# A change to a kernel

A Trainium2 kernel in raw Bass for eight cores. Each change is traced through the code before it is run; then its result is given, and at the end why.

## The inputs

From the reference program:

~~~python
D_MODEL = 1024
BATCH = 1
SEQ = 16384
DEPTH = 1
DEC_BATCH = 2
DEC_SEQ = 8192
PAST_LEN = 128
N_GROUPS = 3
WINDOWS = (128, 512, 2048)
DILATIONS = (1, 4, 16)
HEADS_PER_GROUP = 8
HEAD_DIM = 64
ATTN_WIDTH = HEADS_PER_GROUP * HEAD_DIM
QKV_WIDTH = N_GROUPS * ATTN_WIDTH
CONV_WIDTH = 512
CONV_K = 3
N_BRANCH = 2
IN_WIDTH = 3 * QKV_WIDTH + ATTN_WIDTH + 4 * CONV_WIDTH + N_BRANCH * D_MODEL
RMS_EPS = 1e-6
NEG_BIG = -1e30
kernel_name = "hybrid_dilated_attn_shortconv_encoder"
def setup_inputs(seed: int = 0) -> dict:
    key = jax.random.key(seed)
    ks = jax.random.split(key, 10)
    f32 = jnp.float32
    x_prompt = jax.random.normal(ks[0], (BATCH, SEQ, D_MODEL), f32)
    x_sample = jax.random.normal(ks[1], (DEC_BATCH, DEC_SEQ, D_MODEL), f32)
    norm_g = 1.0 + 0.02 * jax.random.normal(ks[2], (DEPTH, D_MODEL), f32)
    w_in = jax.random.normal(ks[3], (DEPTH, D_MODEL, IN_WIDTH), f32) * D_MODEL ** -0.5
    b_gate = 0.01 * jax.random.normal(ks[4], (DEPTH, N_BRANCH * D_MODEL), f32)
    conv_w = jax.random.normal(ks[5], (DEPTH, CONV_K, CONV_WIDTH), f32) * CONV_K ** -0.5
    w_attn_out = jax.random.normal(ks[6], (DEPTH, ATTN_WIDTH, D_MODEL), f32) * ATTN_WIDTH ** -0.5
    w_conv_out = jax.random.normal(ks[7], (DEPTH, CONV_WIDTH, D_MODEL), f32) * CONV_WIDTH ** -0.5
    w_o = jax.random.normal(ks[8], (DEPTH, D_MODEL, D_MODEL), f32) * D_MODEL ** -0.5
    final_g = 1.0 + 0.02 * jax.random.normal(ks[9], (D_MODEL,), f32)
    return {"x_prompt": x_prompt, "x_sample": x_sample, "norm_g": norm_g, "w_in": w_in,
            "b_gate": b_gate, "conv_w": conv_w, "w_attn_out": w_attn_out,
            "w_conv_out": w_conv_out, "w_o": w_o, "final_g": final_g}
~~~

## The kernel

This version passes the check below. Parts that the changes do not touch are left out, as marked.

~~~python
import contextlib
import dataclasses
import typing
import numpy as np
import ml_dtypes
import concourse.bass as bass
import concourse.mybir as mybir
from concourse.bass_utils import run_bass_kernel_spmd
F32 = mybir.dt.float32
BF16 = mybir.dt.bfloat16
AF = mybir.ActivationFunctionType
ALU = mybir.AluOpType
# ... lines 13 to 17 left out
NOWN = 2048
WIN = 4096
XROWS = 6144
NI = XROWS // 16
EPS = 1e-6
DIL = (1, 4, 16)
VB_T = 192
# ... lines 25 to 28 left out
UNITS = [(0, 0), (0, 1), (0, 2)] + [(hp, g) for hp in (1, 2, 3) for g in (2, 0, 1)]
FIRST_CONV = (1, 0)
# ... lines 31 to 47 left out
        for t, base in enumerate((-64, 64)):
# ... lines 49 to 64 left out
    def __init__(self, sem, by=1):
        self.sem, self.by, self.n = sem, by, 0
        self.now, self.last = {}, None
    def up(self, *keys):
        self.n += self.by
        for k in keys:
            assert k not in self.now, k
            self.now[k] = self.n
        return self.sem, self.by
    def at(self, *key):
        if self.last is None:
            return self.sem, 0
        return self.sem, self.last[key]
    def counted(self):
        self.last, self.now, self.n = self.now, {}, 0
# ... lines 80 to 88 left out
    def ap(self, col, dims, p0=0, npart=128):
        key = (col, tuple(map(tuple, dims)), p0, npart)
        if key not in self.memo:
            self.memo[key] = bass.AP(self.t, self.off + p0 * self.ps + col, [[self.ps, npart]] + [list(d) for d in dims])
        return self.memo[key]
    def cols(self, c0, n, p0=0, npart=128):
        return self.ap(c0, [[1, n]], p0, npart)
# ... lines 96 to 122 left out
def build_program():
# ... lines 124 to 134 left out
    with contextlib.ExitStack() as es:
        def sb(name, shape, dt):
            return es.enter_context(nc.sbuf_tensor(name, shape, dt))
        def signal(name, by=1):
            return Signal(es.enter_context(nc.semaphore(name)), by)
        YB = 119 * 1024
        hnT_t = sb("hnT", [128, 8 * WIN], BF16)
        wbf_t = sb("wbf", [128, 8 * 1024], BF16)
        et_t = sb("et", [128, 2 * 1536], BF16)
        Y_t = sb("Y", [128, YB // 2], BF16)
        cf_t = sb("cf", [128, 64], F32)
        stat_t = sb("stat", [128, 32], F32)
# ... lines 147 to 150 left out
        ps_t = es.enter_context(nc.psum_tensor("ps", [128, 4096], F32))
        hnT, wbf, etv, cf, stat = (Buf(t[:]) for t in (hnT_t, wbf_t, et_t, cf_t, stat_t))
        cbf, patt, ex, ue = (Buf(t[:]) for t in (cbf_t, patt_t, ex_t, ue_t))
        ident = cbf.cols(384, 128)
        def yb(kb, nbytes, dt):
            lo = int(kb * 1024)
            assert lo % 32 == 0 and lo + nbytes <= YB, (kb, nbytes)
            a = Y_t[:, lo // 2:(lo + nbytes) // 2]
            return Buf(a.bitcast(F32) if dt == F32 else a)
        bankv = [Buf(ps_t[:, 512 * b:512 * (b + 1)]) for b in range(8)]
        bankb = [Buf(ps_t[:, 512 * b:512 * (b + 1)].bitcast(BF16)) for b in range(8)]
        bank2 = [Buf(ps_t[:, 512 * b:512 * (b + 2)]) for b in range(7)]
        gattn = yb(0, 16384, BF16)
        gconv = yb(16, 16384, BF16)
# ... lines 165 to 168 left out
        accV = yb(80, 16384, F32)
# ... lines 170 to 182 stand in the diff
        woV = yb(72, 16384, BF16)
# ... lines 184 to 186 left out
        XN = {k: yb(k, 2048, BF16) for k in (24, 26, 30, 80, 82, 84, 86)}
        jk0, jk1, jk3 = yb(28, 2048, BF16), yb(116, 2048, BF16), yb(20, 2048, BF16)
        fgV = [yb(112, 4096, F32), yb(16, 4096, F32)]
        xt3 = [(104, 108, 0, 4, 8, 12, 16, 64, 68), (104, 0, 4, 8, 12, 24, 28)]
        grow, one, idle = yb(96, 4096, F32), yb(100, 512, F32), yb(100.5, 1024, BF16)
        g_in, ones = grow.cols(0, 1024, 0, 1), one.cols(0, 128, 0, 1)
        filled, fence = signal("bank_filled"), signal("first_row_tiles_done")
        act_freed, dve_freed = signal("bank_freed_by_act"), signal("bank_freed_by_dve")
        act_made, dve_made, pool_made = signal("made_by_act"), signal("made_by_dve"), signal("made_by_pool")
        w_in = [signal("weights_in%d" % i, 16) for i in range(8)]
        x_in = {k: signal("x_in%d" % k, 16) for k in XT}
        y_out = [{k: signal("y_out%d_%d" % (h, k), 16) for k in xt3[h]} for h in range(2)]
# ... lines 199 to 202 left out
        vt_turned, carried = signal("values_turned", 16), signal("edges_carried", 16)
        kept = [signal("edges_kept%d" % i, 16) for i in range(2)]
        gb1_in, wo_in = signal("norm_vector_again_in", 16), signal("output_weights_in", 16)
# ... lines 206 to 231 left out
        def unit_group(h, u):
            return 24 * h + u + (h == 0 and u > 0)
# ... lines 234 to 263 left out
        def step(kind, **k):
            steps.append(Step(kind, **k))
            return steps[-1]
        def bank(by, among=None):
            b = among if isinstance(among, int) else min(among or ring["r"], key=lambda x: (ring["at"][x], x))
            ring["i"] += 1
            ring["at"][b] = ring["i"]
            turn_of[b] += 1
            freer[b, turn_of[b]] = by
            return b, turn_of[b]
        def wload(k, js=None, behind=None):
            js = [j for j in (range(4) if js is None else js) if k < 48 and j < len(blocks[k])]
            for j in js:
                s = place(k, j)
                loads_of_place[s] += 1
                load_of[k, j] = (s, loads_of_place[s])
                step("wload", name=(s, loads_of_place[s]), c=blocks[k][j] // 128, x=behind)
        used = set()
        def weights(k, js, banks):
            out = []
            for j in js:
                s, n = load_of[k, j]
                out.append((s, n, (s, n) not in used))
                used.add((s, n))
                last_of_load[s, n] = banks[-1]
            return tuple(out)
        def proj(name, k, j, parts, copies, by="act", among=None, **kw):
# ... lines 291 to 426 left out
        tiles = []
        used_xt, used_xn = {}, {}
        def tile(loads, places, xt, xn, by="dve"):
# ... lines 430 to 438 left out
        own_tiles = [tile([(R16[p] * NI + 64, [(1, 128)], 0, 128)], [(p * 256 + 64, [[1, 128]], 0, [[1, 128]])],
                          XT0[p % 7], XN0[p % 3], "act" if p in (4, 8, 11) else "dve") for p in range(16)]
        near = [span(j, (48, 192), 16, (12, 20, 4, 8)[j], XN0[(16 + j) % 3], "act") for j in range(4)]
        beside = tile([((own0(1) + 128), [(1, 1)], 0, 1)], [], 12, XN0[20 % 3])
        XT0H = (20, 4, 8, 12, 104, 108)
        far = [span(c, i0s, n, XT0H[i % 6], XN0[(21 + i) % 3], "act" if i % 2 else "dve") for i, (c, i0s, n) in enumerate(
            (c, i0s, n) for c in range(4) for i0s, n in (((0,), 32), ((32, 208), 16), ((224,), 32)))]
# ... lines 446 to 455 left out
        def normed(t, kind="norm"):
            step(kind, x=t)
            if t.i in next_in and next_in[t.i].i < 21:
                step("load", x=next_in[t.i])
# ... lines 460 to 485 stand in the diff
        QKV = {"v": (2, vtV, 64, "act"), "k": (1, ktV[0], 64, "dve"), "q": (0, qtV[0], 0, "act")}
        qkv_bank = {}
        def qkv_block(what, p):
            j, buf, c0, by = QKV[what]
            c, x = p // 4, p % 4
            if x == 0:
                qkv_bank[what] = bank(by)
            by_blocks((what, 0, 0, c), 0, j, c, qkv_bank[what],
                      lambda bv: [(buf.ap(c0 + 16 * c, [[4, 4], [64, 32], [1, 4]]), bv.ap(*I4))], by=by, only=(x,))
# ... lines 495 to 500 left out
        step("warm", c=4)
# ... lines 502 to 529 stand in the diff
        def conv_blocks(c, between):
            bs = [conv_bank(j) for j in range(4)]
# ... lines 532 to 547 stand in the diff
            qkv_block("v", 4 + x)
# ... lines 549 to 554 left out
        def own_qkv(what, c):
            j, buf, c0, by = QKV[what]
# ... lines 557 to 603 stand in the diff
        late_fin = []
        def attention_block(h, u, c, last=None):
# ... lines 606 to 617 left out
        def fin_gate(h, k, hp, cc, th):
            bs = (bank("dve"),)
            w = weights(k, (3,), bs)
            step("gate", h=h, hp=hp, c=cc, banks=bs, weights=w, x=th, products=lambda banks: [
# ... lines 622 to 632 stand in the diff
            pending.setdefault((h, u), []).extend(steps[a:])
        pending[0, 0] = [s for s in steps if s.kind in ("proj", "values_turn") and s.ends]
# ... lines 635 to 640 stand in the diff
                k2 = unit_group(h, u + 2) if u < 11 else conv_group(h, FIRST_CONV[h]) + 1
                if gi == 1 and h * 4 + hp + 1 < 8:
                    step("score_factors", c=h * 4 + hp + 1)
                nxt = []
# ... lines 645 to 651 stand in the diff
                        nxt = held + nxt
                per = -(-len(nxt) // 4) if u < 11 else 1
                if gi == 2 and u < 11:
# ... lines 655 to 665 stand in the diff
                        fin_gate(h, k, fhp, cc, thV[cc % 2])
                        fin_rest(h, fhp, cc, thV[cc % 2])
                    if (h, u, c) == (0, 0, 2):
                        for t in far[:6]:
                            step("load", x=t)
# ... lines 671 to 691 stand in the diff
                            step("ones", h=h, u=u + 1, x=done)
                            step("edge_masks", h=h, u=u + 1, x=done)
                        for un, f in nxt[:per]:
# ... lines 695 to 705 stand in the diff
            w = FIRST_CONV[h]
            ring["r"] = tuple(range(8))
            for ct in range(w, 4):
                if (h, ct) == (0, 3):
                    step("norm_vector_again")
# ... lines 711 to 725 stand in the diff
                    step("final_norm_vector", h=0)
                if dt_ in (5, 6):
                    step("output_weights", h=h, c=dt_ - 5)
                if dt_ == 6:
# ... lines 730 to 763 stand in the diff
            if 3 <= n < 19:
                step("square", x=later[n - 3])
                step("root", x=later[n - 3])
            if 4 <= n < 20:
                step("norm", x=later[n - 4])
                step("turn_later", x=later[n - 4])
        def out_tile(h, p, b0):
            return step("out", h=h, c=p, banks=tuple(bank("dve", b) for b in b0))
        for h in range(NHALF):
# ... lines 773 to 776 left out
            if h == 0:
                ring["r"] = (0, 1, 4, 5)
                wload(24 + 1)
                for c in range(4):
# ... lines 781 to 787 stand in the diff
                    o = out_tile(0, p, ((2, 3), (6, 7))[p % 2])
                    if p:
                        step("scale", h=0, c=p - 1)
                        if p + 8 < 16:
                            step("out_load", h=0, c=p + 8)
# ... lines 793 to 803 stand in the diff
                step("final_norm_vector", h=1)
                for p in range(15):
# ... lines 806 to 813 stand in the diff
                        step("scale", h=1, c=13)
# ... lines 815 to 818 left out
        def freed(b, t):
            return (act_freed if freer[b, t] == "act" else dve_freed).at(b, t)
        def key_of(s):
            return s.banks[-1]
        def emptied_last(ready, by):
            mine = [s for s in ready if s.kind in ("proj", "values_turn") and s.ends and s.by == by]
            return mine[-1].banks[0] if mine else None
# ... lines 826 to 841 left out
        def values(s, pv, phase):
            par, pr = s.u % 2, prV[s.name[0] % 2]
            for wide in (True, False):
                for x in range(4):
                    _, lo, hi = tiles_of(s.g, s.c, x)
                    for rt in range(2):
                        hh = rt ^ phase
                        t = (1 - rt) if wide else rt
                        c0 = 0 if wide else 64 * rt
                        n = 128 if wide else 64
                        yield (hh, bankv[pv[hh][0]].cols(x * 128 + c0, n),
                               vbV[par].cols((lo, hi)[t] * VB_T + 64 * hh, 128, 64 * rt, 64),
                               pr.cols(hh * 1024 + x * 256 + t * 128 + c0, n, 64 * rt, 64),
                               wide and x == 0 and phase == 0, phase == 1 and not wide and x == 3)
        def tensor(pe):
            fences = 0
            for s in steps:
# ... lines 859 to 882 left out
                elif s.kind in ("proj", "conv_product", "gate"):
                    (b, t), = s.banks
                    for p, n, fresh in s.weights:
                        if fresh:
# ... lines 887 to 892 stand in the diff
                    for out, w, x, start, stop in s.products(s.banks):
# ... lines 894 to 899 stand in the diff
                elif s.kind == "placed_by_dma":
                    for tile_ in s.x:
                        pe.wait_ge(*xn_turned[tile_.xn].at("own", tile_.i))
# ... lines 903 to 910 left out
                elif s.kind == "values_turn":
                    (b, t), = s.banks
                    if s.x[0] == 0:
                        for by, sig in (("act", act_freed), ("dve", dve_freed)):
                            key = emptied_last([r for r in steps[:steps.index(s)] if r.kind == "proj" and r.name[0] == "v"], by)
                            if key:
                                pe.wait_ge(*sig.at(*key))
                    pe.wait_ge(*freed(b, t - 1))
                    for j, x in enumerate(range(*s.x)):
                        ins = pe.transpose(out=bankb[b].cols(j * 128, 128), in_=vtV.cols(128 * x, 128), identity=ident)
# ... lines 921 to 936 stand in the diff
                                pe.wait_ge(*dve_made.at("scaled", 0, 15))
                                for k in (64, 68):
                                    pe.wait_ge(*y_out[0][k].at(0, 7 + (k == 68)))
# ... lines 940 to 959 stand in the diff
                            ins = pe.matmul(out, lhsT=w, rhs=x, start=True, stop=True, skip_group_check=True)
                            if full:
                                ins.then_inc(*filled.up((b, of_bank[b])))
# ... lines 963 to 979 left out
                elif s.kind in ("gates", "attn_out", "conv_out"):
# ... lines 981 to 987 left out
                    for (b, t), products in zip(s.banks, s.products(s.banks)):
# ... lines 989 to 991 left out
                        ins.then_inc(*filled.up((b, t)))
                elif s.kind == "placed_later":
                    pe.wait_ge(*dve_made.at("segment_in", 3))
                    for k in (80, 84):
# ... lines 996 to 1004 stand in the diff
                        for d_ in range(8):
# ... lines 1006 to 1009 left out
        def scalar(act):
            squares = 0
            for s in steps:
# ... lines 1013 to 1017 left out
                elif s.kind == "square":
# ... lines 1019 to 1022 left out
                    if squares:
                        act.wait_ge(*act_made.at("square", squares - 1))
                    act.activation(out=junk.cols(0, 1024, 0, rows), in_=XT[t.xt].cols(0, 1024, 0, rows), func=AF.Square,
# ... lines 1026 to 1031 stand in the diff
                    for i, (hcol, hd, pcol, pd) in enumerate(s.x.places):
                        ins = act.activation(out=hnT.ap(hcol, [[WIN, 8]] + hd), in_=bankb[b].ap(pcol, [[128, 8]] + pd),
                                             func=AF.Copy)
                    ins.then_inc(*act_freed.up((b, t), ("placed", s.x.i)))
                elif s.kind == "proj" and s.by == "act" and s.ends:
                    (b, t), = s.banks
# ... lines 1038 to 1043 stand in the diff
                    (b, t), = s.banks
                    n = s.x[1] - s.x[0]
                    act.wait_ge(*filled.at(b, t))
# ... lines 1047 to 1082 left out
                elif s.kind == "gate":
                    (b, t), = s.banks
                    act.wait_ge(*filled.at(b, t))
                    n = 16 * s.h + 4 * s.hp + s.c
                    if n > 1:
# ... lines 1088 to 1094 stand in the diff
                    act.wait_ge(*dve_freed.at("gather", 48 * s.h + 12 * s.hp + 8 + s.c, 1))
                    if n > 1:
                        act.wait_ge(*dve_made.at("fin", n - 2))
# ... lines 1098 to 1143 left out
        def vector(dve):
            for s in steps:
# ... lines 1146 to 1167 left out
                elif s.kind in ("norm", "norm_halves"):
# ... lines 1169 to 1178 left out
                    if before is not None:
# ... lines 1180 to 1183 left out
                        else:
                            dve.wait_ge(*filled.at("turned", before.i))
                    dve.wait_ge(*pool_made.at("root", t.i))
                    for x, (c0, n) in enumerate(halves):
                        dve.scalar_tensor_tensor(out=XN[t.xn].cols(c0, n, 0, rows), in0=XT[t.xt].cols(c0, n, 0, rows),
# ... lines 1189 to 1200 stand in the diff
                    for hcol, hd, pcol, pd in s.x.places:
                        ins = dve.tensor_copy(out=hnT.ap(hcol, [[WIN, 8]] + hd), in_=bankb[b].ap(pcol, [[128, 8]] + pd))
                    ins.then_inc(*dve_freed.up((b, t), ("placed", s.x.i)))
# ... lines 1204 to 1235 left out
                elif s.kind == "conv_end":
# ... lines 1237 to 1253 left out
                    U = lambda r0, nr, c0: u_.ap(r0 * 130 + c0, [[130, nr], [1, 128]])
                    A = lambda r0, nr: ca.ap(r0 * 128, [[128, nr], [1, 128]])
# ... lines 1256 to 1295 left out
                elif s.kind == "gate":
                    (b, t), = s.banks
                    n = 16 * s.h + 4 * s.hp + s.c
                    th = s.x.cols(0, 512)
# ... lines 1300 to 1313 stand in the diff
                        ins = dve.tensor_tensor(out=r, in0=accV.cols(c0, 512, p0, 64), in1=r, op=ALU.mult)
                    ins.then_inc(*dve_made.up(("weighted", n)))
# ... lines 1316 to 1341 left out
                elif s.kind in ("out", "out_part"):
# ... lines 1343 to 1347 left out
                    dve.wait_ge(*filled.at(*s.banks[-1]))
# ... lines 1349 to 1365 stand in the diff
                elif s.kind == "sum_last":
                    i = len(tiles) + 31
                    dve.wait_ge(*act_made.at("out", 1, 15, 512))
# ... lines 1369 to 1548 left out
        pieces_of, last_turn = {}, {}
        for s in steps:
            if s.kind == "proj" and s.ends:
                pieces_of.setdefault(s.name[1:3], []).append(s)
            if s.kind == "values_turn":
# ... lines 1554 to 1559 stand in the diff
        for x in signals:
# ... lines 1561 to 1599 left out
    for (sid, t0, S) in lay:
# ... lines 1601 to 1619 left out
~~~

## The check

Each version is built for the chip and then run in the instruction-level simulator with its race detector on. The run must end, and the outputs must be finite and agree with the reference within bounds. A version can fail by a data race, a semaphore race, a deadlock, NaN or inf, wrong values, a read of memory that it has not written, or a refusal by the build. The simulator fills memory that was never written with NaN and refuses most reads of bytes that still belong to an earlier tile. The race detector takes semaphore waits and drains, with what follows from them, as order. Queue order serves between TensorE's matmuls and transposes, except in the row-tile case below; on another engine it does not order a compute instruction's write after an earlier compute instruction's read, whatever the distance. It also counts as data races, when nothing orders them, two engines on one PSUM bank and 32-partition quadrant, reads included; two matmuls from different row tiles of one tiling mode into one bank and quadrant; and two Pool instructions in which different Q7 cores both read or both write the same 16 partitions, the cores being counted from each operand's start partition. A wait on an engine's compute instruction covers its earlier compute instructions. Most reads of SBUF or PSUM bytes last written under another tensor's name are refused, padding included.

## Change 1, to the kernel above

~~~diff
--- before.py
+++ after.py
@@ -170,13 +170,14 @@
         prV = [yb(96 + 4 * i, 4096, BF16) for i in range(2)]
         rscV = [yb(104 + 2 * i, 2048, F32) for i in range(2)]
         thV = [yb(108 + 2 * i, 2048, F32) for i in range(2)]
-        thL = thV + [yb(116.5, 2048, F32), yb(54, 2048, F32)]
+        thL = thV + [yb(48.25, 2048, F32), yb(54, 2048, F32)]
         vtV = yb(112, 5120, BF16)
         vtV2 = yb(22, 5120, BF16)
-        conv_buf = [(yb(32, 8320, F32), yb(40.25, 8192, F32), [yb(48.25 + 2 * i, 2048, F32) for i in range(2)],
-                     [yb(112 + 2 * i, 2048, F32) for i in range(2)], yb(56, 8192, F32)),
-                    (yb(56, 8320, F32), yb(64.5, 8192, F32), [yb(72.5 + 2 * i, 2048, F32) for i in range(2)],
-                     [yb(76.5, 2048, F32), yb(117, 2048, F32)], yb(104, 8192, F32))]
+        hcV = [yb(117, 2048, F32), yb(50.25, 2048, F32)]
+        conv_th = [yb(112 + 2 * i, 2048, F32) for i in range(2)]
+        conv_buf = [(yb(32, 8320, F32), yb(40.25, 8192, F32), hc, conv_th, yb(56, 8192, F32)) for hc in (hcV[::-1], hcV)]
+        first_conv_buf = (yb(56, 8320, F32), yb(64.5, 8192, F32), [yb(72.5 + 2 * i, 2048, F32) for i in range(2)],
+                          [yb(76.5, 2048, F32), yb(117, 2048, F32)], yb(104, 8192, F32))
         mergedV = yb(32, 32768, BF16)
         tgaV = [yb(64 + 4 * i, 2048, F32) for i in range(2)]
         tgcV = [yb(66 + 4 * i, 2048, F32) for i in range(2)]
@@ -460,26 +461,28 @@
         def turn(t, b=None):
             bs = (bank(t.by, b),)
             step("turn", banks=bs, by=t.by, x=t)
-        def conv_bank(j):
-            return bank(("act", "dve", "dve", "dve")[j])
+        def conv_bank(j, b=None):
+            return bank(("act", "dve", "dve", "dve")[j], b)
         conv_n = [0]
         def conv_gate(h, ct, cc, bs, buf):
             step("conv", h=h, g=ct, c=cc, banks=bs, x=(buf, conv_n[0]))
             conv_n[0] += 1
-        def conv_chunk(h, ct, cc, buf):
-            bs = [conv_bank(j) for j in range(4)]
+        def conv_products(h, ct, cc, last_two=(None, None)):
+            bs = [conv_bank(j, b) for j, b in zip(range(4), (None, None, *last_two))]
             for b, j in zip(bs, (0, 1, 3, 2)):
                 conv_product(h, ct, cc, b, j)
-            conv_gate(h, ct, cc, bs, buf)
+            return bs
+        def conv_chunk(h, ct, cc, buf):
+            conv_gate(h, ct, cc, conv_products(h, ct, cc), buf)
         def conv_product(h, ct, cc, b, j):
             w = weights(conv_group(h, ct), (j,), (b,))
             step("conv_product", banks=(b,), weights=w, products=lambda banks: [
                 (bankv[banks[0][0]].cols(0, 512), lhs(w[0][0], kt), own_rhs(h, kt, cc), kt == 0, kt == 7)
                 for kt in range(8)])
-        def conv_end(h, ct, buf):
+        def conv_end(h, ct, buf, at=(None, None)):
             bs, w = (), ()
             if h == 0:
-                bs = (bank("act"), bank("dve"))
+                bs = (bank("act", at[0]), bank("dve", at[1]))
                 w = weights(conv_group(h, ct), (0, 1), bs)
             step("conv_end", h=h, g=ct, banks=bs, weights=w, x=(buf, conv_n[0]))
             conv_n[0] += h == 0
@@ -502,28 +505,30 @@
         step("norm_vector", banks=(bank("act", 6), bank("act", 7)))
         step("warm", c=26)
         wload(0, (0,), behind=own_tiles[0])
-        step("square", x=own_tiles[0])
-        step("root", x=own_tiles[0])
+        for t in own_tiles[:2]:
+            step("square", x=t)
+            step("root", x=t)
         ring["r"] = (0, 1, 4, 6, 7)
+        normed(own_tiles[0], "norm_halves")
         for p in range(4):
             t = own_tiles[p]
-            step("square", x=own_tiles[p + 1])
+            step("square", x=own_tiles[p + 2])
             if p < 3:
                 wload(1, ((0, 1, 3)[p],), behind=own_tiles[p + 1])
             else:
                 wload(1, (2,), behind=own_tiles[4])
-            step("root", x=own_tiles[p + 1])
-            normed(t, "norm_halves")
+            step("root", x=own_tiles[p + 2])
             for x in range(2):
-                step("turn_half", banks=(bank("dve", 2 + x),), by="dve", c=x, x=t)
-            qkv_block("v", p)
-            qkv_block("k", p)
-            if p < 3:
-                step("warm", c=2)
-            if p == 2:
-                for x in range(3):
-                    qkv_block("q", x)
-                step("warm", c=2)
+                step("turn_half", banks=(bank(("act", "dve")[x], 2 + x),), by=("act", "dve")[x], c=x, x=t)
+            normed(own_tiles[p + 1], "norm_halves" if p < 3 else "norm")
+            if p:
+                qkv_block("v", p - 1)
+                qkv_block("k", p - 1)
+            step("warm", c=2)
+        qkv_block("v", 3)
+        qkv_block("k", 3)
+        for x in range(3):
+            qkv_block("q", x)
         step("masks")
         step("edge_masks", h=0, u=0)
         qkv_block("q", 3)
@@ -532,16 +537,14 @@
             for n, (b, j) in enumerate(zip(bs, (0, 1, 3, 2))):
                 between[n]()
                 by_blocks((), 1, j, c, b, kind="conv_product")
-            conv_gate(0, 0, c, bs, conv_buf[1])
+            conv_gate(0, 0, c, bs, first_conv_buf)
         def tile_on(t, b):
             def f():
-                normed(t)
                 turn(t, b)
+                normed(tiles[t.i + 1])
                 step("square", x=tiles[t.i + 2])
                 step("root", x=tiles[t.i + 2])
             return f
-        step("square", x=own_tiles[5])
-        step("root", x=own_tiles[5])
         conv_blocks(0, [tile_on(own_tiles[4 + x], 2 + x % 2) for x in range(4)])
         ring["r"] = (0, 1, 4, 6, 7)
         for x in range(4):
@@ -557,47 +560,46 @@
             proj((what, 0, 0, c), 0, j, lambda bv: [(lambda kt: own_rhs(0, kt, c), bv.cols(0, 512))],
                  lambda bv: [(buf.ap(c0 + 16 * c, [[4, 4], [64, 32], [1, 4]]), bv.ap(*I4))], by=by)
         def turned_on(t):
-            normed(t)
             step("turn_by_dma", x=t)
+            normed(tiles[t.i + 1])
             step("square", x=tiles[t.i + 2])
             step("root", x=tiles[t.i + 2])
+        wload(2, (2,))
         step("placed", x=own_tiles[8:12])
         bs = [None] * 4
         for n, what in enumerate("vkq"):
+            turned_on(own_tiles[12 + n])
             own_qkv(what, 2)
-            turned_on(own_tiles[12 + n])
+        turned_on(own_tiles[15])
         for n, j in enumerate((0, 1, 3, 2)):
             bs[n] = conv_bank(n)
             conv_product(0, 0, 2, bs[n], j)
-            if n == 0:
-                turned_on(own_tiles[15])
-        conv_gate(0, 0, 2, bs, conv_buf[1])
+        conv_gate(0, 0, 2, bs, first_conv_buf)
         step("placed_by_dma", x=own_tiles[12:])
         for what in "vkq":
             own_qkv(what, 3)
         bs = [None] * 4
         for n, j in enumerate((0, 1, 3, 2)):
             bs[n] = conv_bank(n)
-            normed(near[n])
             turn(near[n], 2 + n % 2)
-            if n < 2:
-                step("square", x=near[n + 2])
-                step("root", x=near[n + 2])
+            if n < 3:
+                normed(near[n + 1])
+                step("square", x=tiles[near[n].i + 2])
+                step("root", x=tiles[near[n].i + 2])
+            else:
+                step("norm", x=beside)
             conv_product(0, 0, 3, bs[n], j)
-        conv_gate(0, 0, 3, bs, conv_buf[1])
-        step("square", x=beside)
-        step("root", x=beside)
-        step("norm", x=beside)
+        conv_gate(0, 0, 3, bs, first_conv_buf)
         step("beside", banks=(bank("dve", 2),), by="dve", x=beside)
         step("score_factors", c=0)
-        conv_end(0, 0, conv_buf[1])
         step("placed", x=near)
         edge0("v", 0, 0, 2, vtV)
         edge0("k", 0, 0, 1, ktV[0])
+        conv_end(0, 0, first_conv_buf)
         for a, b in ((0, 6), (6, 12), (12, 17)):
             step("values_turn", banks=(bank("act"),), x=(a, b))
         step("keep", h=0, u=0, hp=0, g=0)
-        wload(2)
+        wload(2, (0, 1))
         n_block = [0]
         block_of = {}
         pending = {}
@@ -622,11 +624,13 @@
                 (bankv[banks[0][0]].cols(0, 512), lhs(w[0][0], kt), own_rhs(h, kt, cc), kt == 0, kt == 7) for kt in range(8)])
         fin_n = [0]
         def fin_rest(h, hp, cc, th):
+            step("fin_reciprocals", h=h, hp=hp, c=cc, x=(th, fin_n[0]))
             step("fin", h=h, hp=hp, c=cc, x=(th, fin_n[0]))
             fin_n[0] += 1
         last = None
         far_at = {(0, 3): (0,), (1, 0): (1, 2), (1, 1): (3, 4, 5), (1, 2): (6, 7, 8), (1, 3): (9, 10, 11)}
         held = []
+        ahead = {}
         def unit_step(h, u, f):
             a = len(steps)
             f()
@@ -635,6 +639,8 @@
         def attention(h):
             nonlocal last, held
             fin = {}
+            if h == 0:
+                begin_unit(0, 1, 2)
             for u in range(12):
                 hp, g = UNITS[u]
                 gi = u % 3
@@ -645,7 +651,7 @@
                 if u < 11:
                     if (h, u) != (0, 2):
                         wload(k2)
-                    nxt = [(u + 1, f) for f in unit_pieces(h, u + 1, vtV)]
+                    nxt = (ahead.pop((h, u + 1), None) or [(u + 1, f) for f in unit_pieces(h, u + 1, vtV)])
                     if (h, u) == (0, 1):
                         nxt, held = nxt[:-4], nxt[-4:]
                     if (h, u) == (0, 2):
@@ -655,11 +661,8 @@
                     for cc, at in enumerate(((u, 1), (u, 3), (u + 1, 1), (u + 1, 3))):
                         fin[at] = (cc, hp, k2)
                 for c in range(4):
-                    if u == 11 and c == 1:
-                        wload(k2, (0, 1, 2))
-                    if u == 11 and c == 3:
-                        for cc in range(4):
-                            fin_gate(h, unit_group(h, 11), 3, cc, thL[cc])
+                    if u == 11 and c in (1, 3):
+                        wload(k2, (0, 1, 2) if c == 1 else (3,))
                     last = attention_block(h, u, c, last)
                     if (u, c) in fin:
                         cc, fhp, k = fin[u, c]
@@ -671,21 +674,34 @@
                         for t in far[:3]:
                             step("square", x=t)
                             step("root", x=t)
-                        for t in far[:2]:
-                            step("norm", x=t)
-                            step("load", x=far[t.i - far[0].i + 6])
+                        for i in range(3):
+                            step("norm", x=far[i])
+                            step("load", x=far[i + 6])
+                        step("square", x=far[3])
+                        step("root", x=far[3])
                     if h == 0:
                         for i in far_at.get((u, c), ()):
                             turn(far[i], next_of_ring())
+                            if i + 4 < 12:
+                                step("square", x=far[i + 4])
+                                step("root", x=far[i + 4])
                             if i + 3 < 12:
-                                step("square", x=far[i + 3])
-                                step("root", x=far[i + 3])
-                            if i + 2 < 12:
-                                step("norm", x=far[i + 2])
-                                if i + 8 < 12:
-                                    step("load", x=far[i + 8])
+                                step("norm", x=far[i + 3])
+                                if i + 9 < 12:
+                                    step("load", x=far[i + 9])
                     if u == 11:
-                        conv_chunk(h, FIRST_CONV[h], c, conv_buf[0])
+                        cc = (1, 2, None, 3)[c]
+                        if cc:
+                            beyond = conv_products(h, FIRST_CONV[h], cc)
+                        if c:
+                            step("fin_reciprocals", h=h, hp=3, c=c - 1, x=(thL[c - 1], fin_n[0]))
+                        if cc:
+                            conv_gate(h, FIRST_CONV[h], cc, beyond, conv_buf[h])
+                        for x in ((0,), (1,), (2, 3), ())[c]:
+                            fin_gate(h, unit_group(h, 11), 3, x, thL[x])
+                        if c:
+                            step("fin", h=h, hp=3, c=c - 1, x=(thL[c - 1], fin_n[0]))
+                            fin_n[0] += 1
                     else:
                         if c == 0:
                             done = last.x["pv"][0] if last.x["pv"] else last.banks[3]
@@ -695,11 +711,20 @@
                             unit_step(h, un, f)
                         nxt = nxt[per:]
                     if (h, u, c) == (0, 2, 0):
-                        wload(k2)
-            wload(k2, (3,))
+                        wload(k2, (3, 0, 1, 2))
+                if u < 10:
+                    begin_unit(h, u + 2, 1)
+                elif u == 10:
+                    step("settled", h=h)
+                    conv_chunk(h, FIRST_CONV[h], 0, conv_buf[h])
             pv = tuple(bank("dve", (0, 1, 6, 7)) for e in range(2))
             step("last_values", h=h, x={"prev": last, "pv": pv})
             last = None
+        def begin_unit(h, u, n):
+            pieces = [(u, f) for f in unit_pieces(h, u, vtV)]
+            for un, f in pieces[:n]:
+                unit_step(h, un, f)
+            ahead[h, u] = pieces[n:]
         def next_of_ring():
             return min(ring["r"], key=lambda x: (ring["at"][x], x))
         def conv(h):
@@ -711,15 +736,16 @@
                 if ct > w:
                     wload(conv_group(h, ct) + 1)
                     for cc in range(4):
-                        conv_chunk(h, ct, cc, conv_buf[0])
-                        if ct - w in (1, 2) and cc % 2:
-                            i = 2 * (ct - w - 1) + cc // 2
-                            fin_rest(h, 3, i, thL[i])
-                conv_end(h, ct, conv_buf[0])
+                        conv_chunk(h, ct, cc, conv_buf[h])
+                        if (ct - w, cc) == (1, 1):
+                            fin_rest(h, 3, 3, thL[3])
+                conv_end(h, ct, conv_buf[h])
         def merge(h):
             base = 24 * h + 16
             ring["r"] = tuple(range(8))
-            parts = []
+            chunk = {}
+            FIRST = (((0, "gates"), (0, "attn_out")), ((1, "gates"), (1, "attn_out")),
+                     ((2, "gates"), (0, "conv_out"), (1, "conv_out"), (2, "attn_out"), (2, "conv_out")))
             for dt_ in range(8):
                 wload(base + dt_ + 1)
                 if h == 0 and dt_ == 5:
@@ -730,34 +756,28 @@
                     for p in range(2 - h):
                         step("out_load", h=h, c=p)
                 for cc in range(4):
-                    bs = tuple(bank(e) for e in ("act", "act", "dve", "dve"))
-                    w = weights(base + dt_, (0, 1, 2), bs)
-                    for j, kind in enumerate(("gates", "attn_out", "conv_out")):
-                        parts.append((kind, merge_product(kind, h, cc, bs, w)))
-                    parts.append(("merge", dict(h=h, g=dt_, c=cc, banks=bs, name=(h, dt_, cc))))
-                    if (dt_, cc) == (0, 0):
-                        continue
-                    if (dt_, cc) == (0, 1):
-                        parts = [parts[i] for i in (0, 1, 4, 5, 2, 3, 6, 7)]
-                    for kind, kw in parts:
-                        step(kind, **kw)
-                    parts = []
+                    n = 4 * dt_ + cc
+                    chunk[n] = (dt_, cc, {})
+                    for kind in FIRST[n] if n < 3 else ((n, "gates"), (n, "attn_out"), (n, "conv_out")):
+                        merge_product(h, kind[1], *chunk[kind[0]])
+                        if kind[1] == "conv_out":
+                            d, c, bs = chunk[kind[0]]
+                            step("merge", h=h, g=d, c=c, banks=bs["gates"] + bs["attn_out"] + bs["conv_out"], name=(h, d, c))
                     if h == 0:
-                        for n in ((0, 1) if (dt_, cc) == (0, 1) else (4 * dt_ + cc,)):
-                            pace(n)
-        def merge_product(kind, h, cc, bs, w):
+                        pace(n)
+        def merge_product(h, kind, dt_, cc, bs):
+            k = 24 * h + 16 + dt_
+            bs[kind] = (bank("act"), bank("act")) if kind == "gates" else (bank("dve"),)
+            w = weights(k, (0, 1) if kind == "gates" else (2,), bs[kind])
             def products(banks):
-                bv = [bankv[b].cols(0, 512) for b, _ in bs]
+                bv = [bankv[b].cols(0, 512) for b, _ in banks]
                 if kind == "gates":
                     return [[(bv[i], lhs(w[i][0], kt), own_rhs(h, kt, cc), kt == 0, kt == 7) for kt in range(8)]
                             for i in range(2)]
                 j = ("attn_out", "conv_out").index(kind)
-                gv = (gattn, gconv)[j]
-                return [[(bv[2 + j], wbf.cols(w[2][0] * 1024 + (4 * j + ct) * 128, 128),
-                          gv.cols(ct * NOWN + cc * 512, 512), ct == 0, ct == 3) for ct in range(4)]]
-            mine = {"gates": (0, 1), "attn_out": (2,), "conv_out": (3,)}[kind]
-            return dict(h=h, c=cc, banks=tuple(bs[i] for i in mine), products=products,
-                        weights=w[:2] if kind == "gates" else w[2:])
+                return [[(bv[0], wbf.cols(w[0][0] * 1024 + (4 * j + ct) * 128, 128),
+                          (gattn, gconv)[j].cols(ct * NOWN + cc * 512, 512), ct == 0, ct == 3) for ct in range(4)]]
+            step(kind, h=h, c=cc, banks=bs[kind], products=products, weights=w)
         def pace(n):
             if n < 16:
                 step("load_later", c=n, x=later[n])
@@ -781,7 +801,6 @@
                     step("segment_in", c=c)
                 for p in range(2, 9):
                     step("out_load", h=0, c=p)
-                step("placed_later")
                 nxt = unit_pieces(1, 0, vtV2)
                 nxt = nxt[:4] + nxt[6:14] + nxt[4:6] + nxt[14:]
                 for p in range(16):
@@ -793,11 +812,14 @@
                     if p == 12:
                         step("ones", h=1, u=0, x=o.banks[1])
                         step("edge_masks", h=1, u=0, x=o.banks[1])
+                    if p == 4:
+                        step("placed_later")
                     if p >= 4 and nxt:
                         unit_step(1, 0, nxt.pop(0))
                 step("scale", h=0, c=15)
                 for f in nxt:
                     unit_step(1, 0, f)
+                begin_unit(1, 1, 5)
             else:
                 for p in range(1, 7):
                     step("out_load", h=1, c=p)
@@ -806,8 +828,8 @@
                     out_tile(1, p, (2 * (p % 4), 2 * (p % 4) + 1))
                     if 0 < p < 14:
                         step("scale", h=1, c=p - 1)
-                        if p + 6 < 16:
-                            step("out_load", h=1, c=p + 6)
+                        if 7 <= p + 5 < 16:
+                            step("out_load", h=1, c=p + 5)
                 for x, (b, c0, n) in enumerate(((6, 0, 512), (7, 512, 256), (0, 768, 256))):
                     step("out_part", c=x, banks=(bank("dve", b),), x=(c0, n))
                     if x == 0:
@@ -887,6 +909,8 @@
                             pe.wait_ge(*w_in[p].at(n))
                     if s.x is not None and s.kind != "gate":
                         for tile_ in s.x:
+                            if tile_.i < 4:
+                                pe.wait_ge(*act_freed.at("first half placed", tile_.i))
                             pe.wait_ge(*(act_freed if tile_.by == "act" else dve_freed).at("placed", tile_.i))
                     if s.begins and t > 1:
                         pe.wait_ge(*freed(b, t - 1))
@@ -894,6 +918,10 @@
                         ins = pe.matmul(out, lhsT=w, rhs=x, start=start, stop=stop)
                     if s.ends:
                         ins.then_inc(*filled.up((b, t)))
+                elif s.kind == "settled":
+                    pe.wait_ge(*vt_turned.at(s.h, 11))
+                    if s.h == 0:
+                        pe.wait_ge(*kept[0].at(10))
                 elif s.kind == "placed":
                     for tile_ in s.x:
                         pe.wait_ge(*(act_freed if tile_.by == "act" else dve_freed).at("placed", tile_.i))
@@ -921,16 +949,22 @@
                     ins.then_inc(*filled.up((b, t)))
                 elif s.kind in ("block", "last_values"):
                     prev, pv = s.x["prev"], s.x["pv"]
-                    if s.kind == "block":
-                        for by, sig in (("act", act_freed), ("dve", dve_freed)):
-                            key = emptied_last(s.x["ready"], by)
-                            if key:
-                                pe.wait_ge(*sig.at(*key))
-                        if s.c == 0:
+                    if s.kind == "last_values" and s.h == 0:
+                        pe.wait_ge(*kept[1].at(11))
+                    if prev is not None:
+                        if prev.c == 0:
                             pe.wait_ge(*pool_made.at("ones", s.h, s.u))
                             pe.wait_ge(*dve_made.at("edge_masks", s.h, s.u))
                             if s.g != 2 and (s.h, s.u) != (0, 0):
                                 pe.wait_ge(*vt_turned.at(s.h, s.u))
+                        for b, t in pv:
+                            pe.wait_ge(*freed(b, t - 1))
+                        pe.wait_ge(*dve_made.at("mask", prev.name[0], 1))
+                        for hh, out, w, x, start, stop in values(prev, pv, 0):
+                            ins = pe.matmul(out, lhsT=w, rhs=x, start=start, stop=stop, skip_group_check=True)
+                        ins.then_inc(*fence.up(s.name or ("last", s.h)))
+                    if s.kind == "block":
+                        if s.c == 0:
                             if s.h == 1:
                                 pe.wait_ge(*carried.at(s.u))
                             if (s.h, s.u) == (1, 0):
@@ -940,20 +974,15 @@
                             if (s.h, s.u) == (1, 1):
                                 for p in range(9, 16):
                                     pe.wait_ge(*y_out[0][xt3[0][p % 9]].at(0, p))
-                        if s.c == 0 and s.h == 0 and s.u > 0:
-                            pe.wait_ge(*kept[(s.u - 1) % 2].at(s.u - 1))
-                        for b, t in s.banks if s.c == 0 else s.banks[1::2]:
+                            if s.h == 0 and s.u > 0:
+                                pe.wait_ge(*kept[(s.u - 1) % 2].at(s.u - 1))
+                        for by, sig in (("act", act_freed), ("dve", dve_freed)):
+                            key = emptied_last(s.x["ready"], by)
+                            if key:
+                                pe.wait_ge(*sig.at(*key))
+                        for b, t in s.banks[1::2]:
                             if t > 1:
                                 pe.wait_ge(*freed(b, t - 1))
-                    elif s.h == 0:
-                        pe.wait_ge(*kept[1].at(11))
-                    if prev is not None:
-                        pe.wait_ge(*dve_made.at("mask", prev.name[0], 1))
-                        for b, t in pv:
-                            pe.wait_ge(*freed(b, t - 1))
-                        for hh, out, w, x, start, stop in values(prev, pv, 0):
-                            ins = pe.matmul(out, lhsT=w, rhs=x, start=start, stop=stop, skip_group_check=True)
-                        ins.then_inc(*fence.up(s.name or ("last", s.h)))
                     if s.kind == "block":
                         of_bank = dict(s.banks)
                         for b, full, out, w, x in scores(s):
@@ -996,9 +1025,10 @@
                         pe.wait_ge(*xn_turned[k].at("later", 12 + (k == 84) * 2))
                 elif s.kind in ("out", "out_part"):
                     p, h = (s.c, s.h) if s.kind == "out" else (15, 1)
-                    if s.kind == "out" and p == 0:
-                        pe.wait_ge(*dve_made.at("merged", h, 7, 3))
-                        pe.wait_ge(*wo_in.at(h, 1))
+                    if s.kind == "out" and p % 4 == 0:
+                        pe.wait_ge(*dve_made.at("merged", h, 7, p // 4))
+                        if p == 0:
+                            pe.wait_ge(*wo_in.at(h, 1))
                     spans = [(512 * i, 512) for i in range(2)] if s.kind == "out" else [s.x]
                     for (b, t), (c0, n) in zip(s.banks, spans):
                         pe.wait_ge(*freed(b, t - 1))
@@ -1026,6 +1056,12 @@
                                    scale=1.0 / 32, accum_out=stat.cols(2 * (t.i % 16), 1, 0, rows)
                                    ).then_inc(*act_made.up(("square", squares), ("square of", t.i)))
                     squares += 1
+                elif s.kind == "turn_half" and s.by == "act":
+                    (b, t), = s.banks
+                    (hcol, hd, pcol, pd), = s.x.places
+                    act.wait_ge(*filled.at(b, t))
+                    act.activation(out=hnT.ap(4 * s.c * WIN + hcol, [[WIN, 4]] + hd), in_=bankb[b].ap(pcol, [[128, 4]] + pd),
+                                   func=AF.Copy).then_inc(*act_freed.up((b, t), ("first half placed", s.x.i)))
                 elif s.kind == "turn" and s.by == "act":
                     (b, t), = s.banks
                     act.wait_ge(*filled.at(b, t))
@@ -1038,6 +1074,8 @@
                     act.wait_ge(*filled.at(b, t))
                     if s.name[1:] in ((0, 1, 4), (0, 1, 0)) and s.name[0] != "v":
                         act.wait_ge(*dve_made.at("conv_end", 0, 0))
+                    if s.name[0] == "v" and s.name[1:3] in turn_before and s is pieces_of[s.name[1:3]][0]:
+                        act.wait_ge(*vt_turned.at(*turn_before[s.name[1:3]]))
                     (out, in_), = s.copies(s.banks)
                     act.activation(out=out, in_=in_, func=AF.Copy).then_inc(*act_freed.up((b, t)))
                 elif s.kind == "values_turn":
@@ -1088,7 +1126,7 @@
                         act.wait_ge(*dve_made.at("fin", n - 2 if s.hp < 3 else 16 * s.h + 11))
                     act.activation(out=s.x.cols(0, 512), in_=bankv[b].cols(0, 512), func=AF.Tanh,
                                    scale=0.5).then_inc(*act_made.up(("gate_tanh", n)))
-                elif s.kind == "fin":
+                elif s.kind == "fin_reciprocals":
                     n = s.x[1]
                     rsc = rscV[n % 2]
                     ca, cb = s.c * 512, NOWN + s.c * 512
@@ -1189,12 +1227,12 @@
                                                  scalar=stat.cols(2 * (t.i % 16) + 1, 1, 0, rows),
                                                  in1=gb.cols(c0, n, 0, rows), op0=ALU.mult, op1=ALU.mult
                                                  ).then_inc(*dve_made.up(("norm", t.i, x), *([("normed", t.i)] if c0 + n == 1024 else [])))
-                elif s.kind == "turn_half":
+                elif s.kind == "turn_half" and s.by == "dve":
                     (b, t), = s.banks
                     (hcol, hd, pcol, pd), = s.x.places
                     dve.wait_ge(*filled.at(b, t))
                     dve.tensor_copy(out=hnT.ap(4 * s.c * WIN + hcol, [[WIN, 4]] + hd), in_=bankb[b].ap(pcol, [[128, 4]] + pd)
-                                    ).then_inc(*dve_freed.up((b, t), *([("placed", s.x.i)] if s.c else [])))
+                                    ).then_inc(*dve_freed.up((b, t), ("placed", s.x.i)))
                 elif s.kind == "turn" and s.by == "dve":
                     (b, t), = s.banks
                     dve.wait_ge(*filled.at(b, t))
@@ -1300,14 +1338,17 @@
                     dve.wait_ge(*act_made.at("gate_tanh", n))
                     dve.scalar_tensor_tensor(out=th, in0=th, scalar=1.0, in1=bankv[b].cols(0, 512), op0=ALU.add,
                                              op1=ALU.mult).then_inc(*dve_freed.up((b, t)))
-                elif s.kind == "fin":
-                    th, n = s.x[0].cols(0, 512), s.x[1]
+                elif s.kind == "fin_reciprocals":
+                    n = s.x[1]
                     rsc = rscV[n % 2]
                     dve.wait_ge(*act_made.at("denominators", n))
                     for j in range(2):
                         r = rsc.cols(256 * j, 256)
                         ins = dve.reciprocal(out=r, in_=r)
                     ins.then_inc(*dve_made.up(("reciprocals", n)))
+                elif s.kind == "fin":
+                    th, n = s.x[0].cols(0, 512), s.x[1]
+                    rsc = rscV[n % 2]
                     dve.wait_ge(*dve_made.at("reciprocals", n))
                     for p0, c0 in ((0, s.c * 512), (64, NOWN + s.c * 512)):
                         r = rsc.cols(0, 512, p0, 64)
@@ -1349,17 +1390,15 @@
                     dve.scalar_tensor_tensor(out=xt, in0=bank2[min(s.banks[0][0], 6)].cols(0, 1024) if s.kind == "out"
                                              else bankv[s.banks[0][0]].cols(0, n), scalar=0.5, in1=xt, op0=ALU.mult,
                                              op1=ALU.add).then_inc(*dve_freed.up(*s.banks, ("residual", h, p, c0)))
-                    if s.kind == "out":
-                        i = len(tiles) + 16 * h + p
-                        dve.wait_ge(*act_made.at("root", h, p))
-                        dve.reciprocal(out=stat.cols(2 * (i % 16) + 1, 1), in_=stat.cols(2 * (i % 16), 1)
-                                       ).then_inc(*dve_made.up(("reciprocal", h, p)))
                 elif s.kind == "scale":
                     p, h = s.c, s.h
                     i = len(tiles) + 16 * h + p
                     xt = XT[xt3[h][p % len(xt3[h])]].cols(0, 1024)
                     if p == 0:
                         dve.wait_ge(*fg_in[h].at("in"))
+                    dve.wait_ge(*act_made.at("root", h, p))
+                    dve.reciprocal(out=stat.cols(2 * (i % 16) + 1, 1), in_=stat.cols(2 * (i % 16), 1)
+                                   ).then_inc(*dve_made.up(("reciprocal", h, p)))
                     dve.wait_ge(*dve_made.at("reciprocal", h, p))
                     dve.scalar_tensor_tensor(out=xt, in0=xt, scalar=stat.cols(2 * (i % 16) + 1, 1), in1=fgV[h].cols(0, 1024),
                                              op0=ALU.mult, op1=ALU.mult).then_inc(*dve_made.up(("scaled", h, p)))
@@ -1554,6 +1593,8 @@
                 pieces_of[0, 0].append(s)
             if s.kind == "vturn":
                 last_turn[s.h, s.u] = s
+        with_turns = list(last_turn)
+        turn_before = dict(zip(with_turns[1:], with_turns))
         programs = (("sync", sync), ("scalar", scalar), ("vector", vector), ("tensor", tensor), ("gpsimd", gpsimd))
         for _, program in programs:
             program(Count())
~~~

### Trace

1. The diff, hunk by hunk:
   - Y carving: `thL[2]` moves to 48.25. `hcV` sits at 117 and 50.25, `conv_th` at 112 and 114. `conv_buf[h]` differs by half only in `hc` order, and `first_conv_buf` keeps the old second set.
   - Helpers: `conv_products`, optional banks for `conv_bank` and `conv_end`.
   - Opening: norms run one tile further ahead. Half 0 of `turn_half` goes to ACT (bank 2), half 1 to DVE (bank 3).
   - Later tiles: norm of tile i+1 follows the turn of tile i. `conv_end` moves behind `edge0`, and the load of group 2 is split.
   - `fin` is split into `fin_reciprocals` and `fin`.
   - Attention: `begin_unit` starts projections of unit u+2 at the end of unit u. `settled` and conv chunk 0 go before unit 11. Far tiles run one further ahead.
   - Merge: each chunk allocates banks per product, with a `FIRST` order for chunks 0 to 2.
   - Output: `placed_later` at p == 4, `begin_unit(1, 1, 5)`, reloads one tile later.
   - PE waits: two keys per early tile, `settled`, reordered block waits, merged waits per quarter.
   - ACT: new half-turn branch and a `vt_turned` wait. DVE: reciprocal moves from `out` to `scale`.

2. Y space. `conv_buf` holds 32 to 40.125, 40.25 to 48.25 and 56 to 64. `thL[2]` is 48.25 to 50.25, `hc` 50.25 to 52.25, `thL[3]` 54 to 56. `hcV[0]` is 117 to 119: 119*1024 bytes, exactly `YB`, and `vtV` ends at 117. All starts are multiples of 32 bytes. Within the set nothing overlaps.

3. Opening tiles. Tiles 0 and 1 are squared first. Trip p squares p+2, turns p and norms p+1, so p = 3 norms tile 4. `tile_on` then turns 4, norms 5 and squares 6. In the printed `turned_on` chain, tile 15 norms 16 (`near[0]`) and squares 17. `near[2]` squares tile 20 (`beside`), and n == 3 norms it. No tile in the printed steps is normed twice or skipped.

4. Does a reader of tiles 0 to 3 see both halves? `hnT` columns for c = 0 are ACT's and for c = 1 DVE's. PE waits `act_freed.at("first half placed", tile_.i)` and then `dve_freed ... "placed"`. ACT increments the first key and DVE the second. Both engines write bf16 SBUF from PSUM, which is legal, and they touch banks 2 and 3, never the same one.

5. `begin_unit(0, 1, 2)` puts early pieces of unit 1 ahead of block (0,0,0). `wload(2, (2,))` is first, consistent with the v block being needed soonest. Could ACT overwrite `vtV` while PE transposes unit 0 from it? The `values_turn` steps precede these projections on PE. ACT waits `filled`, and a wait on a PE instruction covers its earlier ones.

6. For u+2 at the end of unit u, `vtV` may still be read by the turning DMA of unit u+1. The new ACT line `act.wait_ge(*vt_turned.at(*turn_before[...]))` on the first v piece holds the overwrite. That DMA's step is emitted with unit u+1's pieces, which `per = ceil(len/4)` exhausts during unit u, so ACT does not wait on a later step of its own. Units with g == 2 never had a `vt_turned` wait on PE, so their values appear to reach `vbV` without that turn. Whether their first piece writes `vbV` of the same parity is in the omitted `unit_pieces`. The held four pieces of unit 2 are in the same position.

7. Half 1: `begin_unit(1, 1, 5)` may write `vtV` (112 to 117) where `fgV[0]` (112 to 116) is read by `scale` 15. The old order was block (1,0)'s wait on `("scaled", 0, 15)`. Now ACT's first v piece waits `vt_turned.at(1, 0)`. If twelve pieces are popped in the loop, that turn is emitted after scale 15. A queue that issues the store of tile 15 would have waited for `scaled` before the turn. The issuing code is left out, so this is plausible order, not a shown fault.

8. Block waits. `ones`, `edge_masks` and `vt_turned` moved under `prev.c == 0`. Then `s` is block c = 1 of the same unit, so `s.u` is the right key, and the values of c = 0 are emitted just below it. For `last_values` prev.c is 3 and nothing is missed.

9. The all-bank `freed` wait for c == 0 is reduced to `s.banks[1::2]`. Between units the score banks would be emptied in pairs by earlier blocks. At (0,0,0), `beside` left bank 2 for DVE. Whether a later PE wait covers that use is in omitted lines. At (1,0,0) the pair's first bank may carry an early unit 1 projection. The score banks are set in omitted lines, so the question stays open.

10. Conv chunk 0 before block 11 now precedes the values of block (10,3). Which `hc` does it use? In half 0 the first conv uses n = 0 to 3 and `conv_end` uses 4, so chunk 0 has n = 5, index 1 if taken mod 2: `hcV[::-1][1]`, at 117. Half 0 then uses fifteen numbers, so half 1 starts at 20, index 0: `hcV[0]`, again 117. The 50.25 buffer is first used by chunk 1, after block 11's c = 0 has issued those values on PE. `conv_th` over `vtV` is held by `settled` (`vt_turned.at(s.h, 11)`, and `kept[0].at(10)`): the conv products follow it on PE, and their `filled` carries the order.

11. Unit 11 finish. Gates x = 0, 1, (2, 3) come at c = 0, 1, 2. Reciprocals and `fin` of c-1 come at c = 1, 2, 3, and the fourth in `conv` at (1, 1). Every gate precedes its `fin`, `fin_n` advances once per pair, and `thL` gives four distinct buffers. `fin` still waits `("reciprocals", n)`.

12. Merge. Chunks 0 and 1 take three banks each, and chunk 2's gates bring the total to eight. The next allocation reuses the oldest, which in a plain cycle is chunk 0's gates bank. Can conv_out 0 wait on a merge that needs conv_out 0? The bank is freed by ACT, with gates the only products marked "act". ACT's gate reading needs gates 0 only, provided its omitted branch keeps that form. After merge 0 and merge 1, attn_out 2 waits for DVE on chunk 0, which is then complete. No cycle shows. `banks=gates + attn_out + conv_out` keeps the old four-bank order.

13. Output. `out` waits `("merged", h, 7, p // 4)` at p = 0, 4, 8, 12. DVE reaches that after every earlier dt, and tile p reads only quarter p // 4. The reciprocal in `scale` waits `("root", h, p)` and is itself waited on before use. Half 1 loads 1 to 6 before the loop, then p+5 = 7 to 15 for p = 2 to 10, each once.

14. Weighing. No printed access is shown unordered. The riskiest new access is the early `vtV` write, closed in the normal case by ACT's `vt_turned` wait. Dropped score-bank waits at the first block of half 1, and g == 2 early values, remain possible data races that hidden lines decide. The `hc` parity and the added waits agree with the lifetimes that can be traced, so a pass is forecast, with a data race as the main alternative.

Verdict before the run: it passes the check (chance of passing: 64 in 100).

### Result

The version failed with a data race.

~~~text
RaceCondition: Single-core race (core 0)
WRITE(Y) without proper synchronization with prior op READ(Y) which is DVE instruction #608, but this WRITE is only synchronized with DVE instructions through #604.
Prior Instruction I-4219 : DVE TensorScalarPtr out=[dt.float32@Y_set+4096:[[30464, 128], [1, 1024]]] in=[dt.float32@Y_set+4096:[[30464, 128], [1, 1024]], dt.float32@stat_set+1:[[32, 128], [1, 1]], dt.float32@Y_set+28672:[[30464, 128], [1, 1024]]] op0=AluOpType.mult reverse0=False op1=AluOpType.mult reverse1=False apply_transpose=False is_tensor_scalar_addr=False is_scalar_tensor_tensor=True is_tensor_tensor_scan=False negate_second_output=False  update:S[made_by_dve]++1
Current Instruction I-1869 : ACT Activation out=[dt.bfloat16@Y_set+57344:[[60928, 128], [1, 512]]] in=[dt.float32@ps_set+512:[[4096, 128], [1, 512]], 0, 1, 0] func=ActivationFunctionType.Copy  update:S[bank_freed_by_act]++1
~~~

## Trying a fix

Step 7 names the pair: ACT I-1869 writes `vtV` at bf16 element 57344, 112 KiB, where DVE #608, `scale` 15, reads `fgV[0]` at float 28672; ACT's order stops at #604. The block (1, 0) waits now follow `begin_unit(1, 1, 5)`, so a PE step ahead of it must repeat them.

~~~diff
--- before.py
+++ after.py
@@ -820,4 +820,5 @@
                 for f in nxt:
                     unit_step(1, 0, f)
+                step("output_read")
                 begin_unit(1, 1, 5)
             else:
@@ -919,4 +920,8 @@
                     if s.ends:
                         ins.then_inc(*filled.up((b, t)))
+                elif s.kind == "output_read":
+                    pe.wait_ge(*dve_made.at("scaled", 0, 15))
+                    for k in (64, 68):
+                        pe.wait_ge(*y_out[0][k].at(0, 7 + (k == 68)))
                 elif s.kind == "settled":
                     pe.wait_ge(*vt_turned.at(s.h, 11))
~~~

PE holds the first early product of unit (1, 1) until `scaled` 15, and ACT's wait on `filled` carries that order to its `vtV` write. The stores from 64 and 68 are covered too, in case the early key or query copies land there. Both waits count earlier steps, so no cycle is expected. The hidden score banks, carried edges and early g == 2 values may still hold a second race. Chance of passing: 66 in 100.

The patched version passed the check.

The run confirms that the order through PE removes the race; the patched version was not run on a chip. The patch cures it but adds more order than needed: early products write only PSUM, yet wait for `scaled` 15. "must repeat them" is false: an ACT wait for `scaled` 15 orders this write too. The waits for 64 and 68 guess at left-out lines, and no run tested them alone.

## Why change 1 failed

The check counts a write after another engine's read as ordered only by waits or drains and what follows from them. Formerly the `vtV` products followed block (1,0)'s wait on PE, and `filled` carried it to ACT. The Trainium skill's architecture page calls unsynchronised access by two engines a real hazard, so a chip could scale tile 15 by overwritten norm values (not run).

The trace in hindsight. Step 7 reached the exact pair, `fgV[0]` against the early `vtV` write, and named the old PE wait. It then let the pair go: "A queue that issues the store of tile 15 would have waited for `scaled` before the turn." No printed line gives that order, so it was assumed.

The printed lines pointed the other way. `turn_before` maps (1,1) to the turn before it, likely that of (1,0), whose values stand in `vtV2` at 22 KiB. That wait tells ACT when `vtV2` has been turned, not when `fgV[0]` has been read. Being emitted after `step("scale", h=0, c=15)` orders nothing between PE, ACT and DVE.

Step 14 repeated the error by calling the early `vtV` write closed by ACT's `vt_turned` wait, and left it off the list of possible races.

The races that steps 9 and 6 left open (the thinned bank waits, and the early values of g == 2) did not show: the patched version keeps those lines and passes. Its added PE wait may itself order some banks at half 1's first block.

To carry over. When work is moved ahead of a block that carries a wait, list each buffer that wait guarded, including other names on the same bytes, and find a wait, or a chain of waits, before the moved write that reaches the old reader. When the old reader is a compute instruction, a wait for a different buffer's transfer counts only if that transfer was itself ordered after the old reader.
